# A change to a kernel

A Trainium2 kernel in Tile for eight cores. Each change is traced through the code before it is run; then its result is given, and at the end why.

## The inputs

From the reference program:

~~~python
D_MODEL = 1024
BATCH = 1
SEQ = 1024
DEPTH = 2
EXPAND = 2
D_INNER = EXPAND * D_MODEL
N_HEADS = 8
HEAD_QK = D_MODEL // N_HEADS
HEAD_V = D_INNER // N_HEADS
QK_W = N_HEADS * HEAD_QK
CONV_K = 4
CHUNK = 64
NORM_EPS = 1e-6
N_MIXERS = 2
N_GDN = (DEPTH + 1) // 2
N_MLSTM = DEPTH // 2
GDN_IN = 2 * QK_W + 2 * D_INNER + 2 * N_HEADS
MLSTM_IN = 2 * QK_W + 3 * D_INNER + 2 * N_HEADS
kernel_name = 'hybrid_gdn_mlstm_interleaved'
_drawn_inputs = setup_float32
def setup_float32(seed: int = 0) -> dict:
    key = jax.random.key(0)
    ks = jax.random.split(key, 16)
    nrm = jax.random.normal
    x = nrm(ks[0], (BATCH, SEQ, D_MODEL), jnp.float32)
    norm_w = 1.0 + 0.02 * nrm(ks[1], (DEPTH, D_MODEL), jnp.float32)
    final_norm_w = 1.0 + 0.02 * nrm(ks[2], (D_MODEL,), jnp.float32)
    gdn_w_in = nrm(ks[3], (N_GDN, D_MODEL, GDN_IN), jnp.float32) * D_MODEL ** -0.5
    gdn_conv_w = nrm(ks[4], (N_GDN, CONV_K, 2 * QK_W + D_INNER), jnp.float32) * CONV_K ** -0.5
    gdn_a_log = jnp.log(jax.random.uniform(ks[5], (N_GDN, N_HEADS), jnp.float32, 1.0, 16.0))
    dt = jnp.exp(jax.random.uniform(ks[6], (N_GDN, N_HEADS), jnp.float32, jnp.log(1e-3), jnp.log(1e-1)))
    gdn_dt_bias = dt + jnp.log(-jnp.expm1(-dt))
    gdn_norm_w = 1.0 + 0.02 * nrm(ks[7], (N_GDN, HEAD_V), jnp.float32)
    gdn_w_out = nrm(ks[8], (N_GDN, D_INNER, D_MODEL), jnp.float32) * D_INNER ** -0.5
    mlstm_w_in = nrm(ks[9], (N_MLSTM, D_MODEL, MLSTM_IN), jnp.float32) * D_MODEL ** -0.5
    mlstm_conv_w = nrm(ks[10], (N_MLSTM, CONV_K, 2 * QK_W), jnp.float32) * CONV_K ** -0.5
    mlstm_i_bias = 0.1 * nrm(ks[11], (N_MLSTM, N_HEADS), jnp.float32)
    mlstm_f_bias = jnp.linspace(3.0, 6.0, N_HEADS, dtype=jnp.float32)[None, :] + 0.1 * nrm(ks[12], (N_MLSTM, N_HEADS), jnp.float32)
    mlstm_norm_w = 1.0 + 0.02 * nrm(ks[13], (N_MLSTM, HEAD_V), jnp.float32)
    mlstm_w_out = nrm(ks[14], (N_MLSTM, D_INNER, D_MODEL), jnp.float32) * D_INNER ** -0.5
    return {'x': x, 'norm_w': norm_w, 'final_norm_w': final_norm_w,
            'gdn_w_in': gdn_w_in, 'gdn_conv_w': gdn_conv_w, 'gdn_a_log': gdn_a_log, 'gdn_dt_bias': gdn_dt_bias,
            'gdn_norm_w': gdn_norm_w, 'gdn_w_out': gdn_w_out,
            'mlstm_w_in': mlstm_w_in, 'mlstm_conv_w': mlstm_conv_w, 'mlstm_i_bias': mlstm_i_bias,
            'mlstm_f_bias': mlstm_f_bias, 'mlstm_norm_w': mlstm_norm_w, 'mlstm_w_out': mlstm_w_out}
def setup_float32(seed=0):
    import zlib
    import numpy as np
    out = dict(_drawn_inputs(seed))
    spreads = {}
    factors = {'final_norm_w': 7.719, 'gdn_norm_w': 5.015, 'mlstm_i_bias': 64.0, 'mlstm_norm_w': 33.368}
    for name, (base, spread) in spreads.items():
        noise = np.random.default_rng([zlib.crc32(name.encode()), seed]).standard_normal(out[name].shape)
        drawn = base * np.exp(spread * noise) if base else spread * noise
        out[name] = __import__('jax').numpy.asarray(drawn.astype(out[name].dtype))
    for name, factor in factors.items():
        out[name] = (out[name] * factor).astype(out[name].dtype)
    return out
def setup_inputs():
    return {k: jnp.asarray(v).astype(jnp.bfloat16) for k, v in setup_float32(0).items()}
~~~

## The kernel

This version passes the check below.

~~~python
from concourse import mybir
import concourse.bass as bass
import numpy as np
import ml_dtypes
BF = mybir.dt.bfloat16
F32 = mybir.dt.float32
I32 = mybir.dt.int32
ACT = mybir.ActivationFunctionType
OP = mybir.AluOpType
LV = [1, 2, 4, 8, 16, 32, 64]
EPS = 1e-6
QS = 128.0 ** -0.5
LN2 = 0.6931471805599453
def input_shard_spec():
    return {}
def _consts():
    ident = np.eye(128, dtype=np.float32)
    masks = np.zeros((128, 7, 64), np.float32)
    i = np.arange(128)
    for l, b in enumerate(LV):
        c = np.arange(64)
        masks[:, l, :] = ((i[:, None] // (2 * b)) == (c[None, :] // b)) & (((i[:, None] // b) % 2) == 1)
    cb = np.concatenate([ident, masks.reshape(128, 448)], 1).astype(ml_dtypes.bfloat16)
    U = np.triu(np.ones((128, 128), np.float32))
    PS = (i[:, None] % 64 == i[None, :] % 64).astype(np.float32)
    PS4 = (i[:, None] % 32 == i[None, :] % 32).astype(np.float32)
    cf = np.concatenate([ident, U, PS, PS4], 1).astype(np.float32)
    return cb, cf
def kernel(tc, ins, outs):
    nc = tc.nc
    G = [list(range(8))]
    V, S, P, T = nc.vector, nc.scalar, nc.gpsimd, nc.tensor
    cbn, cfn = _consts()
    cb_d = nc.inline_tensor(cbn, name="cb_d")
    cf_d = nc.inline_tensor(cfn, name="cf_d")
    pid = nc.sync.partition_id()
    with tc.sbuf_pool(name="k", bufs=1) as kp, tc.sbuf_pool(name="w", bufs=2) as wp, \
            tc.psum_pool(name="ps", bufs=1) as pp_, \
            tc.block(schedule_with_timeline_sim=True):
        def pj(shape=(128, 512), dt=F32, name="pj"):
            return pp_.tile(list(shape), dt, name=name, tag="pj", bufs=2)
        def pjo(c, shape):
            return pj(shape) if c % 2 == 1 else pp_.tile(list(shape), F32, name="pjo", tag="o")
        def mm(shape, dt=F32, name="mm"):
            return pp_.tile(list(shape), dt, name=name, tag="mm", bufs=1)
        def iv(shape, dt=F32, name="iv"):
            return pp_.tile(list(shape), dt, name=name, tag="iv", bufs=2)
        def ob(shape, dt=F32, name="ob"):
            return pp_.tile(list(shape), dt, name=name, tag="ob", bufs=1)
        def act(out, in_, f, bias=0.0, scale=1.0, accum_out=None):
            return S.activation(out=out, in_=in_, func=f, bias=bias, scale=scale, accum_out=accum_out)
        x = ins["x"]
        xth = [kp.tile([128, 4, 1024], BF, name=f"xt{h}", tag="xt", bufs=1) for h in range(2)]
        xt = [xth[c // 4][:, c % 4, :] for c in range(8)]
        w1d = ins["gdn_w_in"][0].rearrange("(k p) n -> p k n", p=128)
        w2d = ins["mlstm_w_in"][0].rearrange("(k p) n -> p k n", p=128)
        w1qkv = kp.tile([128, 8, 512], BF, name="w1qkv", tag="w1qkv")
        w1z = kp.tile([128, 8, 256], BF, name="w1z")
        w1g = kp.tile([128, 8, 2], BF, name="w1g")
        w2z = kp.tile([128, 8, 258], BF, name="w2z")
        w2qk = kp.tile([128, 8, 256], BF, name="w2qk")
        wo1 = [kp.tile([128, 4, 1024], BF, name=f"wo1{i}", tag="wo", bufs=4) for i in range(4)]
        cb = kp.tile([128, 576], BF, name="cb")
        cf = kp.tile([128, 512], F32, name="cf")
        rowsA = kp.tile([16, 128], BF, name="rowsA")
        nwb = kp.tile([128, 2, 256], BF, name="nwb")
        rowsB = kp.tile([24, 128], BF, name="rowsB")
        grow = kp.tile([1, 4], BF, name="grow")
        frow = kp.tile([128, 512], BF, name="frow")
        frow4 = kp.tile([128, 256], BF, name="frow4")
        xr = [kp.tile([128, 512], BF, name=f"xr{h}") for h in range(2)]
        D = nc.sync.dma_start
        S.dma_start(out=cb[:], in_=cb_d[:, :])
        for c in range(4):
            D(out=xt[c], in_=x[0, c * 128:(c + 1) * 128, :])
        P.dma_start(out=rowsA[0:16, :], in_=ins["norm_w"].rearrange("l (k p) -> (l k) p", p=128))
        cw1 = ins["gdn_conv_w"][0]
        cw2 = ins["mlstm_conv_w"][0]
        for n, key in enumerate(("gdn_a_log", "gdn_dt_bias", "mlstm_i_bias", "mlstm_f_bias")):
            D(out=grow[:, n:n + 1], in_=ins[key][0:1, bass.ds(pid, 1)])
        def qk_cols(w, m):
            return w.rearrange("p k (a m i) -> p k a m i", a=2, m=2)[:, :, :, m, :]
        for m in (1, 0):
            for a in range(2):
                D(out=qk_cols(w1qkv[:, :, 0:256], m)[:, :, a, :], in_=w1d[:, :, bass.ds(pid * 128 + (m * 1024 + a * 64), 64)])
        with nc.allow_non_contiguous_dma(reason="gate columns"):
            D(out=w1g[:, :, 0:1], in_=w1d[:, :, bass.ds(pid + 6144, 1)], allow_slow_non_contiguous=True)
            D(out=w1g[:, :, 1:2], in_=w1d[:, :, bass.ds(pid + 6152, 1)], allow_slow_non_contiguous=True)
        D(out=cf[:], in_=cf_d[:, :])
        for m in range(2):
            D(out=rowsB[0:8, 64 * m:64 * m + 64],
              in_=cw1[:, bass.ds(pid * 128 + m * 1024, 128)].rearrange("t (a i) -> a t i", a=2))
        D(out=rowsB[8:16, :], in_=cw1[:, bass.ds(pid * 256 + 2048, 256)].rearrange("t (m c) -> m t c", m=2))
        for m in range(2):
            D(out=rowsB[16:24, 64 * m:64 * m + 64],
              in_=cw2[:, bass.ds(pid * 128 + m * 1024, 128)].rearrange("t (a i) -> a t i", a=2))
        D(out=w1qkv[:, :, 256:512], in_=w1d[:, :, bass.ds(pid * 256 + 2048, 256)])
        D(out=nwb[:, 0, :], in_=ins["gdn_norm_w"][0].partition_broadcast(128))
        D(out=nwb[:, 1, :], in_=ins["mlstm_norm_w"][0].partition_broadcast(128))
        D(out=w1z[:], in_=w1d[:, :, bass.ds(pid * 256 + 4096, 256)])
        for c in range(4, 8):
            D(out=xt[c], in_=x[0, c * 128:(c + 1) * 128, :])
        for ch in range(2):
            D(out=xr[0][64 * ch:64 * ch + 64, :],
              in_=x[0, :, ch * 512:(ch + 1) * 512][bass.ds(pid * 64, 64), :])
        for ch in range(4):
            for q in range(2):
                D(out=xr[1][32 * ch:32 * ch + 32, q * 256:(q + 1) * 256],
                  in_=x[0, :, ch * 256:(ch + 1) * 256][bass.ds(pid * 32 + (512 + q * 256), 32), :])
        wod1 = ins["gdn_w_out"][0].rearrange("(k p) n -> p k n", p=128)
        wod2 = ins["mlstm_w_out"][0].rearrange("(k p) n -> p k n", p=128)
        for kk in range(4):
            D(out=wo1[kk][:], in_=wod1[:, 4 * kk:4 * kk + 4, :])
        for m in range(2):
            for a in range(2):
                D(out=qk_cols(w2qk[:], m)[:, :, a, :], in_=w2d[:, :, bass.ds(pid * 128 + (m * 1024 + a * 64), 64)])
        D(out=w2z[:, :, 0:256], in_=w2d[:, :, bass.ds(pid * 256 + 6144, 256)])
        with nc.allow_non_contiguous_dma(reason="gate columns"):
            D(out=w2z[:, :, 256:257], in_=w2d[:, :, bass.ds(pid + 8192, 1)], allow_slow_non_contiguous=True)
            D(out=w2z[:, :, 257:258], in_=w2d[:, :, bass.ds(pid + 8200, 1)], allow_slow_non_contiguous=True)
        fw = ins["final_norm_w"]
        for ch in range(2):
            D(out=frow[64 * ch:64 * ch + 64, :],
              in_=fw[ch * 512:(ch + 1) * 512].partition_broadcast(64))
        for ch in range(4):
            D(out=frow4[32 * ch:32 * ch + 32, :],
              in_=fw[ch * 256:(ch + 1) * 256].partition_broadcast(32))
        ident = cb[:, 0:128]
        masks = cb[:, 128:576]
        identf = cf[:, 0:128]
        U = cf[:, 128:256]
        PS = cf[:, 256:384]
        PS4 = cf[:, 384:512]
        ones = kp.tile([128, 1], BF, name="ones")
        onesf = kp.tile([128, 128], F32, name="onesf")
        lnc = kp.tile([128, 1], F32, name="lnc")
        V.memset(ones[:], 1.0)
        V.memset(onesf[:], 1.0)
        V.memset(lnc[:], float(np.log(0.25 * QS)))
        epsc = kp.tile([128, 1], F32, name="epsc")
        V.memset(epsc[:], EPS)
        Xb = []
        for l in range(7):
            t = kp.tile([128, 512], BF, name=f"Xb{l}")
            P.tensor_copy(out=t[:].rearrange("p (c i) -> p c i", c=4), in_=ident.unsqueeze(1).broadcast_to([128, 4, 128]))
            Xb.append(t)
        Sg = kp.tile([128, 5, 256], BF, name="Sg")
        V.memset(Sg[:, 0, :], 0.0)
        Sm = kp.tile([128, 3, 257], BF, name="Sm")
        P.memset(Sm[:, 0, :], 0.0)
        vaug = [kp.tile([128, 4, 257], BF, name=f"vaug{h}") for h in range(2)]
        for h in range(2):
            P.memset(vaug[h][:, :, 256:257], 1.0)
        mcar = kp.tile([1, 1], F32, name="mcar")
        V.memset(mcar[:], 0.0)
        uid = [0]
        def sm(n, dt=F32):
            uid[0] += 1
            return kp.tile([128, n], dt, name=f"sm{uid[0]}")
        def tt(out, a, b, op, e=None):
            (e or V).tensor_tensor(out=out, in0=a, in1=b, op=op)
        def ts(out, a, s1, s2, o0, o1, e=None):
            (e or V).tensor_scalar(out=out, in0=a, scalar1=s1, scalar2=s2, op0=o0, op1=o1)
        def stt(out, a, s, b, o0, o1, accum_out=None):
            V.scalar_tensor_tensor(out=out, in0=a, scalar=s, in1=b, op0=o0, op1=o1, accum_out=accum_out)
        def seed(y, xin):
            V.tensor_scalar(out=y.bitcast(I32), in0=xin.bitcast(I32), scalar1=-0.5, scalar2=1597463007.0,
                            op0=OP.mult, op1=OP.add)
        def rsqrt(xin, n, steps=2):
            y, a = sm(n), sm(n)
            seed(y[:], xin)
            for _ in range(steps):
                stt(a[:], y[:], -0.5, y[:], OP.mult, OP.mult)
                tt(a[:], a[:], xin, OP.mult)
                stt(y[:], a[:], 1.5, y[:], OP.add, OP.mult)
            return y[:]
        def s1(tag):
            return wp.tile([128, 1], F32, name=tag, tag=tag, bufs=3)
        def rsqrt1(xin):
            y, xh = s1("ry"), s1("rx")
            seed(y[:], xin)
            V.tensor_scalar(out=xh[:], in0=xin, scalar1=-0.5, scalar2=None, op0=OP.mult)
            for it in range(2):
                a, y2 = s1(f"ra{it}"), s1(f"rb{it}")
                ts(a[:], y[:], xh[:], y[:], OP.mult, OP.mult)
                ts(y2[:], a[:], 1.5, y[:], OP.add, OP.mult)
                y = y2
            return y[:]
        def warm(n, lhsT, rhs, tag):
            pd = pp_.tile([128, 512], F32, name="warm", tag=tag)
            for _ in range(n):
                T.matmul(pd[:, 0:rhs.shape[-1]], lhsT, rhs, start=True, stop=True)
        def log1pexp_negabs(y, n):
            ab, u, l, e, p = sm(n), sm(n), sm(n), sm(n), sm(n)
            stt(ab[:], y, -1.0, y, OP.mult, OP.min)
            act(u[:], ab[:], ACT.Exp)
            ts(l[:], u[:], LN2 - 1.0, 1.0, OP.mult, OP.add)
            tt(l[:], l[:], u[:], OP.mult)
            for _ in range(2):
                act(e[:], l[:], ACT.Exp, scale=-1.0)
                stt(p[:], u[:], 1.0, e[:], OP.add, OP.mult)
                stt(l[:], l[:], -1.0, p[:], OP.add, OP.add)
            return l[:]
        warm(16, Sg[:, 0, 0:128], Sg[:, 0, :], "o")
        colsA = kp.tile([128, 16], F32, name="colsA")
        colsB = kp.tile([128, 24], F32, name="colsB")
        prA = mm([128, 16], BF)
        T.transpose(prA[:], rowsA[:], ident[0:16, 0:16])
        V.tensor_copy(out=colsA[:], in_=prA[:])
        onesrow = kp.tile([1, 128], BF, name="onesrow")
        V.memset(onesrow[:], 1.0)
        P.tensor_scalar(out=nwb[:, 0, :], in0=nwb[:, 0, :], scalar1=0.5, scalar2=0.0, op0=OP.mult, op1=OP.add)
        P.tensor_scalar(out=nwb[:, 1, :], in0=nwb[:, 1, :], scalar1=0.25, scalar2=0.0, op0=OP.mult, op1=OP.add)
        dg = kp.tile([128, 24, 64], BF, name="dg")
        def gate_consts():
            pg = mm([128, 4])
            T.matmul(pg[:], onesrow[:], grow[:], start=True, stop=True)
            V.tensor_copy(out=gb[:], in_=pg[:])
            act(nea[:], gb[:, 0:1], ACT.Exp)
            V.tensor_scalar(out=nea[:], in0=nea[:], scalar1=-1.0, scalar2=None, op0=OP.mult)
        def conv_consts():
            prB = mm([128, 24], BF)
            T.transpose(prB[:], rowsB[:], ident[0:24, 0:24])
            V.tensor_copy(out=colsB[:], in_=prB[:])
            for n in range(24):
                P.tensor_scalar(out=dg[:, n, :], in0=PS[:, 0:64], scalar1=colsB[:, n:n + 1], scalar2=0.0, op0=OP.mult, op1=OP.add)
        gb = kp.tile([128, 4], F32, name="gb")
        nea = kp.tile([128, 1], F32, name="nea")
        W2 = {}
        def load2():
            w2vo = kp.tile([128, 8, 512], BF, name="w2vo")
            W2["vo"] = w2vo
            D(out=w2vo[:, :, 0:256], in_=w2d[:, :, bass.ds(pid * 256 + 2048, 256)])
            D(out=w2vo[:, :, 256:512], in_=w2d[:, :, bass.ds(pid * 256 + 4096, 256)])
        W2["wo"] = [None] * 4
        def load_wo2(kk, tag, bufs, gate=None):
            W2["wo"][kk] = kp.tile([128, 4, 1024], BF, name=f"wo2{kk}", tag=tag, bufs=bufs)
            if gate is None:
                D(out=W2["wo"][kk][:], in_=wod2[:, 4 * kk:4 * kk + 4, :])
            else:
                with tc.issue_after(gate.ins):
                    D(out=W2["wo"][kk][:], in_=wod2[:, 4 * kk:4 * kk + 4, :])
        hT1 = kp.tile([128, 8, 1024], BF, name="hT1")
        rbs, r4s, rhs_ = [], [], []
        def x_stage(hf):
            ssq = sm(4)
            def sumsq(c):
                h = wp.tile([128, 1024], BF, name="hx", tag=("dif", "vT")[c % 2], bufs=1)
                if c == 1 or (c == 3 and hf == 1):
                    stt(h[:], xt[4 * hf + c], 1.0, xt[4 * hf + c], OP.mult, OP.mult, accum_out=ssq[:, c:c + 1])
                else:
                    act(h[:], xt[4 * hf + c], ACT.Square, accum_out=ssq[:, c:c + 1])
            for c in range(3):
                sumsq(c)
            for k2 in range(4):
                ph = (iv if hf == 0 and k2 >= 2 else pj)([128, 2, 512], BF)
                for k1 in range(2):
                    k = 2 * k2 + k1
                    for c in range(4):
                        T.transpose(ph[:, k1, c * 128:(c + 1) * 128], xt[4 * hf + c][:, k * 128:(k + 1) * 128], ident)
                for k1 in range(2):
                    k = 2 * k2 + k1
                    o = hT1[:, k, hf * 512:(hf + 1) * 512]
                    if k1 == 0:
                        ev = S.activation(out=o, in_=ph[:, k1, :], func=ACT.Copy, bias=0.0, scale=colsA[:, k:k + 1])
                    else:
                        V.tensor_scalar(out=o, in0=ph[:, k1, :], scalar1=colsA[:, k:k + 1], scalar2=None, op0=OP.mult)
            with tc.issue_after(ev.ins):
                sumsq(3)
            v = sm(4)
            ts(v[:], ssq[:], 1.0 / 1024, EPS, OP.mult, OP.add)
            r4 = rsqrt(v[:], 4)
            r4s.append(r4)
            rh = sm(4)
            V.tensor_scalar(out=rh[:], in0=r4, scalar1=0.5, scalar2=None, op0=OP.mult)
            rhs_.append(rh)
        def rstd_rows(hf):
            r4 = r4s[hf]
            pr = mm([128, 4, 128])
            for c in range(4):
                T.matmul(pr[:, c, :], r4[:, c:c + 1].to_broadcast([128, 128]), identf, start=True, stop=True)
            rb = wp.tile([128, 512], F32, name="rb", tag="rb", bufs=1)
            S.copy(out=rb[:], in_=pr[:].rearrange("p c i -> p (c i)"))
            rbs.append(rb)
        def conv_silu(pre, m, dgi, outs_):
            pcs = [pj(), pj()]
            for t in range(4):
                for h in range(2):
                    for r in range(2):
                        rs = slice(64 * r, 64 * r + 64)
                        T.matmul(pcs[r][64 * h:64 * h + 64, :], dg[rs, (dgi + h) * 4 + t, :], pre[rs, m + h, t:t + 512],
                                 start=(t == 0), stop=(t == 3), tile_position=(64 * r, 64 * h), skip_group_check=True)
            for r in (1, 0):
                th = wp.tile([128, 512], BF, name="th", tag="th")
                act(th[:], pcs[r][:], ACT.Tanh, scale=0.5)
                stt(outs_[r], th[:], 1.0, pcs[r][:], OP.add, OP.mult)
        pres = [kp.tile([128, n, 515], BF, name=f"pre{i}", tag="pre", bufs=2) for i, n in ((0, 4), (1, 4))]
        def mk_pre(i):
            if i >= 2:
                pres.append(kp.tile([128, 2, 515], BF, name=f"pre{i}", tag="pre", bufs=2))
            if i % 2 == 0:
                P.memset(pres[i][:, :, 0:3], 0.0)
            else:
                V.tensor_copy(out=pres[i][:, :, 0:3], in_=pres[i - 1][:, :, 512:515])
            return pres[i]
        hT2 = [kp.tile([128, 4096], BF, name=f"hT2{h}") for h in range(2)]
        snd = [kp.tile([128, 1024], BF, name=f"snd{h}", tag="snd", bufs=2) for h in range(4)]
        rcv = [kp.tile([128, 1024], BF, name=f"rcv{h}") for h in range(2)] * 2
        h2T = [kp.tile([128, 512], BF, name=f"h2T{h}", tag="h2T", bufs=2) for h in range(2)]
        on = [kp.tile([128, 512], BF, name=f"on{h}", tag="h2T", bufs=2) for h in range(2)]
        og = [hT1[:, 4 * h:4 * h + 4, :].rearrange("p a (b f) -> p (a b) f", b=2) for h in range(2)]
        x1 = [kp.tile([128, 512], F32, name=f"x1{h}") for h in range(2)]
        def gdn(hf, cc):
            hs = slice(hf * 512, hf * 512 + 512)
            qk = wp.tile([128, 2, 512], BF, name="qk", tag="qk")
            vT = wp.tile([128, 2, 512], BF, name="vT", tag="vT", bufs=1)
            def proj1(m):
                pp = pj()
                for k in range(8):
                    T.matmul(pp[:], w1qkv[:, k, m * 128:(m + 1) * 128], hT1[:, k, hs], start=(k == 0), stop=(k == 7))
                tt(pre1[:, m, 3:515], pp[:], rbs[hf][:], OP.mult)
            zs = wp.tile([128, 4, 256], BF, name="zs", tag="zs")
            gt = sm(8)
            gtv = gt[:].rearrange("p (c g) -> p c g", g=2)
            pgt = mm([128, 8])
            for c in range(4):
                for k in range(8):
                    T.matmul(pgt[:, 2 * c:2 * c + 2], hT1[:, k, hf * 512 + c * 128:hf * 512 + (c + 1) * 128], w1g[:, k, :],
                             start=(k == 0), stop=(k == 7))
            tt(gtv, pgt[:].rearrange("p (c g) -> p c g", g=2), r4s[hf].unsqueeze(2).broadcast_to([128, 4, 2]), OP.mult)
            if hf == 0:
                gate_consts()
            rstd_rows(hf)
            if hf == 0:
                conv_consts()
            def zproj():
                for c in range(4):
                    pz = pj([128, 256])
                    for k in range(8):
                        T.matmul(pz[:], hT1[:, k, hf * 512 + c * 128:hf * 512 + (c + 1) * 128], w1z[:, k, :],
                                 start=(k == 0), stop=(k == 7))
                    th = wp.tile([128, 256], BF, name="thz", tag="thz", bufs=1)
                    act(th[:], pz[:], ACT.Tanh, scale=rhs_[hf][:, c:c + 1])
                    stt(zs[:, c, :], th[:], 1.0, pz[:], OP.add, OP.mult)
                    tt(zs[:, c, :], zs[:, c, :], nwb[:, 0, :], OP.mult, P)
            pre1 = mk_pre(hf)
            proj1(1)
            proj1(0)
            y, g, beta = sm(4), sm(4), sm(4)
            V.tensor_scalar(out=y[:], in0=gtv[:, :, 0], scalar1=gb[:, 1:2], scalar2=None, op0=OP.add)
            l = log1pexp_negabs(y[:], 4)
            stt(g[:], y[:], 0.0, l, OP.max, OP.add)
            V.tensor_scalar(out=g[:], in0=g[:], scalar1=nea[:], scalar2=None, op0=OP.mult)
            act(beta[:], gtv[:, :, 1], ACT.Tanh, scale=0.5)
            ts(beta[:], beta[:], 0.5, 0.5, OP.mult, OP.add)
            pgc = mm([128, 8])
            T.matmul(pgc[:, 0:4], U, g[:], start=True, stop=True)
            T.matmul(pgc[:, 4:8], onesf[:], g[:], start=True, stop=True)
            gc = sm(8)
            V.tensor_copy(out=gc[:], in_=pgc[:])
            gtot = gc[:, 4:8]
            ngc, egc, egt, ekd = sm(4), sm(4), sm(4), sm(4)
            V.tensor_scalar(out=ngc[:], in0=gc[:, 0:4], scalar1=-1.0, scalar2=None, op0=OP.mult)
            act(egc[:], gc[:, 0:4], ACT.Exp)
            act(egt[:], gtot, ACT.Exp)
            tt(ekd[:], gtot, gc[:, 0:4], OP.subtract)
            act(ekd[:], ekd[:], ACT.Exp)
            prb = mm([128, 4, 128])
            for c in range(4):
                T.matmul(prb[:, c, :], g[:, c:c + 1].to_broadcast([128, 128]), U, start=True, stop=True)
            egb = wp.tile([128, 512], BF, name="egb", tag="egb", bufs=1)
            act(egb[:], prb[:].rearrange("p c i -> p (c i)"), ACT.Exp)
            E = wp.tile([128, 4, 128], BF, name="E", tag="E", bufs=1)
            dif = wp.tile([128, 4, 128], F32, name="dif", tag="dif", bufs=1)
            for c in range(4):
                V.tensor_scalar(out=dif[:, c, :], in0=prb[:, c, :], scalar1=ngc[:, c:c + 1], scalar2=0.0,
                                op0=OP.add, op1=OP.min)
            act(E[:], dif[:], ACT.Exp)
            P.affine_select(out=E[:], in_=E[:], pattern=[[0, 4], [1, 128]], compare_op=OP.is_ge, fill=0.0,
                            base=0, channel_multiplier=-1)
            conv_silu(pre1, 0, 0, [qk[:, 0, :], qk[:, 1, :]])
            def ssq_cols(m):
                sq = wp.tile([128, 512], BF, name="sq1", tag="sq1", bufs=1)
                act(sq[:], qk[:, m, :], ACT.Square)
                pq = mm([128, 4])
                for c in range(4):
                    T.matmul(pq[:, c:c + 1], sq[:, c * 128:(c + 1) * 128], ones[:], start=True, stop=True)
                v4 = sm(4)
                ts(v4[:], pq[:], 0.25, EPS, OP.mult, OP.add)
                return rsqrt(v4[:], 4)
            rk = sm(4)
            V.tensor_scalar(out=rk[:], in0=ssq_cols(1), scalar1=0.5, scalar2=None, op0=OP.mult)
            Dc, hb, kbc, kdc = sm(4), sm(4), sm(4), sm(4)
            tt(Dc[:], beta[:], rk[:], OP.mult)
            V.tensor_scalar(out=hb[:], in0=beta[:], scalar1=0.5, scalar2=None, op0=OP.mult)
            tt(kbc[:], Dc[:], egc[:], OP.mult)
            tt(kdc[:], rk[:], ekd[:], OP.mult)
            dm = wp.tile([128, 7, 4, 64], BF, name="dm", tag="dm", bufs=1)
            mk = masks.rearrange("p (l c) -> p l c", l=7)
            for c in range(4):
                P.tensor_scalar(out=dm[:, :, c, :], in0=mk, scalar1=Dc[:, c:c + 1], scalar2=-1.0, op0=OP.mult, op1=OP.mult)
            qg = wp.tile([128, 512], BF, name="qg", tag="qg")
            tt(qg[:], qk[:, 0, :], egb[:], OP.mult)
            AB = wp.tile([128, 4, 2, 128], BF, name="AB", tag="AB")
            for c2 in range(2):
                pk = mm([128, 2, 2, 128])
                for c1 in range(2):
                    c = 2 * c2 + c1
                    T.matmul(pk[:, c1, :, :], qk[:, 1, c * 128:(c + 1) * 128], qk[:, :, c * 128:(c + 1) * 128], start=True, stop=True)
                for c1 in range(2):
                    c = 2 * c2 + c1
                    stt(AB[:, c, :, :], pk[:, c1, :, :], rk[:, c:c + 1],
                        E[:, c, :].unsqueeze(1).broadcast_to([128, 2, 128]), OP.mult, OP.mult)
            yield
            Tm = wp.tile([128, 4, 128], BF, name="Tm", tag="Tm", bufs=1)
            Vm = wp.tile([128, 4, 128], BF, name="Vm", tag="Vm")
            idb = ident.unsqueeze(1).broadcast_to([128, 4, 128])
            P.tensor_copy(out=Tm[:], in_=idb)
            P.tensor_copy(out=Vm[:], in_=idb)
            pA = iv([128, 2, 4, 64], name="pA")
            pB = iv([128, 4, 64], name="pB")
            for l, b in enumerate(LV):
                yield
                ev = lambda t: t.rearrange("p c (n two b) -> p c two n b", two=2, b=b)
                fl = lambda t: t.rearrange("p c i -> p (c i)").rearrange("p (m two b) -> p two m b", two=2, b=b)
                ml = lambda t: t.rearrange("p c (n b) -> p (c n) b", b=b)
                for c in range(4):
                    T.matmul(pA[:, 0, c, :], AB[:, c, 1, :], ev(Tm[:])[:, c, 0], start=True, stop=True)
                xe = Xb[l][:].rearrange("p (m two b) -> p two m b", two=2, b=b)
                tt(xe[:, 0], ml(pA[:, 0]), ml(dm[:, l, :, :]), OP.mult)
                if b != 64:
                    xc = Xb[l][:].rearrange("p (c n two b) -> p c two n b", c=4, two=2, b=b)
                    T.matmul(pB[:], ident, fl(Tm[:])[:, 0], start=True, stop=False, skip_group_check=True)
                    for c in range(4):
                        T.matmul(pB[:, c, :], Vm[:, c, :], xc[:, c, 0], start=False, stop=(c == 3), skip_group_check=True)
                for c in range(4):
                    T.matmul(pA[:, 1, c, :], Xb[l][:, c * 128:(c + 1) * 128], ev(Vm[:])[:, c, 1], start=True, stop=True)
                if b != 64:
                    S.copy(out=fl(Tm[:])[:, 0], in_=ml(pB[:]))
                S.copy(out=fl(Vm[:])[:, 1], in_=ml(pA[:, 1]))
            yield
            for m in (2, 3):
                proj1(m)
            conv_silu(pre1, 2, 2, [vT[:, 0, :], vT[:, 1, :]])
            rq = sm(4)
            V.tensor_scalar(out=rq[:], in0=ssq_cols(0), scalar1=0.5 * QS, scalar2=None, op0=OP.mult)
            vk = wp.tile([128, 4, 384], BF, name="vk", tag="vk")
            vb, kb = vk[:, :, 0:256], vk[:, :, 256:384]
            kd = wp.tile([128, 4, 128], BF, name="kd", tag="kd")
            for c2 in range(2):
                pt = mm([128, 2, 3, 128], BF)
                for c1 in range(2):
                    c = 2 * c2 + c1
                    cs = slice(c * 128, (c + 1) * 128)
                    T.transpose(pt[:, c1, 0, :], qk[:, 1, cs], ident)
                    T.transpose(pt[:, c1, 1, :], vT[:, 0, cs], ident)
                    T.transpose(pt[:, c1, 2, :], vT[:, 1, cs], ident)
                for c1 in range(2):
                    c = 2 * c2 + c1
                    act(kb[:, c, :], pt[:, c1, 0, :], ACT.Copy, scale=kbc[:, c:c + 1])
                    V.tensor_scalar(out=kd[:, c, :], in0=pt[:, c1, 0, :], scalar1=kdc[:, c:c + 1], scalar2=None, op0=OP.mult)
                    act(vb[:, c, :].rearrange("p (b a i) -> p a b i", a=2, b=2), pt[:, c1, 1:3, :].rearrange("p a (b i) -> p a b i", b=2),
                        ACT.Copy, scale=hb[:, c:c + 1])
            uw = wp.tile([128, 4, 384], BF, name="uw", tag="uw", bufs=1)
            MT = wp.tile([128, 4, 128], BF, name="MT", tag="MT", bufs=1)
            for c in range(4):
                pu = iv([128, 384])
                T.matmul(pu[:], Vm[:, c, :], vk[:, c, :], start=True, stop=True)
                S.copy(out=uw[:, c, :], in_=pu[:])
            pM = iv([128, 4, 128])
            for c in range(4):
                T.matmul(pM[:, c, :], uw[:, c, 256:384], kd[:, c, :], start=True, stop=True)
            for c in range(4):
                stt(MT[:, c, :], ident, egt[:, c:c + 1], pM[:, c, :], OP.mult, OP.subtract)
            pw = iv([128, 4, 128])
            for c in range(4):
                T.matmul(pw[:, c, :], kb[:, c, :], Vm[:, c, :], start=True, stop=True)
            nwk = wp.tile([128, 4, 128], BF, name="nwk", tag="nwk")
            S.mul(out=nwk[:], in_=pw[:], mul=-1.0)
            zproj()
            yield
            s2, rqr = sm(4), sm(4)
            stt(s2[:], rq[:], 1.0 / 256, rq[:], OP.mult, OP.mult)
            tt(rqr[:], rq[:], r4s[hf], OP.mult)
            for c in range(4):
                gci = 4 * hf + c
                pS = pp_.tile([128, 256], F32, name="pS", tag="ch")
                T.matmul(pS[:], kd[:, c, :], uw[:, c, 0:256], start=True, stop=False)
                T.matmul(pS[:], MT[:, c, :], Sg[:, gci % 5, :], start=False, stop=True)
                S.copy(out=Sg[:, (gci + 1) % 5, :], in_=pS[:])
            ozs, ss4 = [], sm(4)
            for c in range(4):
                yield
                gci = 4 * hf + c
                pw2 = iv([128, 256], name="pw2")
                T.matmul(pw2[:], Vm[:, c, :], vb[:, c, :], start=True, stop=False)
                T.matmul(pw2[:], nwk[:, c, :], Sg[:, gci % 5, :], start=False, stop=True)
                w = wp.tile([128, 256], BF, name="w", tag="w")
                S.copy(out=w[:], in_=pw2[:])
                po = pp_.tile([128, 256], F32, name="po", tag=("o", "ch")[c % 2])
                T.matmul(po[:], qg[:, c * 128:(c + 1) * 128], Sg[:, gci % 5, :], start=True, stop=False)
                T.matmul(po[:], AB[:, c, 0, :], w[:], start=False, stop=True)
                js = wp.tile([128, 256], BF, name="js", tag="js", bufs=1)
                act(js[:], po[:], ACT.Square, accum_out=ss4[:, c:c + 1])
                oz = wp.tile([128, 256], BF, name="oz", tag="oz", bufs=4)
                tt(oz[:], po[:], zs[:, c, :], OP.mult)
                ozs.append(oz)
            tt(ss4[:], ss4[:], s2[:], OP.mult)
            V.tensor_scalar(out=ss4[:], in0=ss4[:], scalar1=EPS, scalar2=None, op0=OP.add)
            sc = sm(4)
            tt(sc[:], rsqrt(ss4[:], 4), rqr[:], OP.mult)
            for c in range(4):
                oz = ozs[c]
                if c % 2:
                    act(oz[:], oz[:], ACT.Copy, scale=sc[:, c:c + 1])
                else:
                    V.tensor_scalar(out=oz[:], in0=oz[:], scalar1=sc[:, c:c + 1], scalar2=None, op0=OP.mult)
                send_chunk(oz, hf, c)
            yield
            exchange(hf)
            yield
        def send_chunk(oz, xi, c):
            pt = ob([128, 2, 128], BF)
            for e in range(2):
                T.transpose(pt[:, e, :], oz[:, e * 128:(e + 1) * 128], ident)
            cp = S.copy if c % 2 else V.tensor_copy
            if xi % 2 == 0:
                cp(out=snd[xi][:].rearrange("p (r e t) -> p r e t", r=8, e=2)[:, 2 * c:2 * c + 2, :, :],
                   in_=pt[:].rearrange("p e (s t) -> p s e t", s=2))
            else:
                o = qv(snd[xi], xi)[:, c // 2, 4 * (c % 2):4 * (c % 2) + 4]
                cp(out=o, in_=pt[:].rearrange("p e (s t) -> p s e t", s=4))
        def qv(t, xi):
            if xi == 1:
                return t[:].rearrange("p (r q e t) -> p q r e t", q=2, r=8, e=2)
            return t[:].rearrange("p (q r e t) -> p q r e t", q=2, r=8, e=2)
        def exchange(xi, q=None):
            if xi < 3:
                o, i_ = rcv[xi][:], snd[xi][:]
            else:
                o, i_ = rcv[xi][:, q * 512:(q + 1) * 512], snd[xi][:, q * 512:(q + 1) * 512]
            sem = cc.sems[xi if not q else 8]
            n = cc.remote_dma_broadcast_einops(o.rearrange("p (r f) -> p r f", r=8), i_.rearrange("p (r f) -> p r f", r=8),
                                               remote_sem=sem, rearrange="R p S f -> S p R f")
            cc.wait_inc(sem, n, acquire=[o])
        def outproj4(q, wo, xi, py):
            rv = qv(rcv[xi], xi)
            for k in range(16):
                for ch in range(4):
                    T.matmul(py[32 * ch:32 * ch + 32, :], rv[:, q, k // 2, k % 2, :],
                             wo[k // 4][:, k % 4, ch * 256:(ch + 1) * 256],
                             start=(k == 0), stop=(k == 15), tile_position=(0, 32 * ch), skip_group_check=True)
        def sumsq4(xo, ss, q, ps):
            js = wp.tile([128, 512], BF, name="js2", tag="h2", bufs=1)
            act(js[:, 0:256], xo, ACT.Square, accum_out=ss[:, q:q + 1])
        def layer1_out1():
            py = ob([128, 2, 256])
            ss = sm(2)
            for q in range(2):
                outproj4(q, wo1, 1, py[:, q, :])
            for q in range(2):
                xo = x1[1][:, q * 256:(q + 1) * 256]
                tt(xo, py[:, q, :], xr[1][:, q * 256:(q + 1) * 256], OP.add)
                sumsq4(xo, ss, q, ob)
            pp = ob([128, 2])
            T.matmul(pp[:], PS4, ss[:], start=True, stop=True)
            v = sm(2)
            ts(v[:], pp[:], 1.0 / 1024, EPS, OP.mult, OP.add)
            rr = rsqrt(v[:], 2)
            h2 = wp.tile([128, 512], BF, name="h2", tag="h2", bufs=1)
            for q in range(2):
                V.tensor_scalar(out=h2[:, q * 256:(q + 1) * 256], in0=x1[1][:, q * 256:(q + 1) * 256],
                                scalar1=rr[:, q:q + 1], scalar2=None, op0=OP.mult)
            pt = ob([128, 2, 2, 4, 32], BF)
            for q in range(2):
                for j in range(2):
                    T.transpose(pt[:, q, j, :, :].rearrange("p a t -> p (a t)"),
                                h2[:, q * 256 + j * 128:q * 256 + (j + 1) * 128], ident)
            mine = h2T[1][:].rearrange("p (q t a j) -> p q j a t", q=2, t=32, a=4)
            wcol = colsA[:, 8:16].rearrange("p (a j) -> p j a", j=2)
            for q in range(2):
                for j in range(2):
                    tt(mine[:, q, j], pt[:, q, j], wcol[:, j, :].unsqueeze(2).broadcast_to([128, 4, 32]), OP.mult)
            n = cc.remote_dma_broadcast_einops(hT2[1][:].rearrange("p (q r f) -> p q r f", q=2, r=8),
                                               h2T[1][:].rearrange("p (q f) -> p q f", q=2),
                                               remote_sem=cc.sems[5], repeat="R p q f -> S p q R f")
            cc.wait_inc(cc.sems[5], n, acquire=[hT2[1][:]])
        def layer2_out1(q):
            py = (mm if q == 0 else ob)([128, 256])
            outproj4(q, W2["wo"], 3, py[:])
            if q == 0:
                x2s.append(wp.tile([128, 2, 256], F32, name="rb", tag="rb", bufs=1))
            x2 = x2s[0][:, q, :]
            tt(x2, py[:], x1[1][:, q * 256:(q + 1) * 256], OP.add)
            ss = sm(1)
            sumsq4(x2, ss, 0, ob)
            pp = (mm if q == 0 else ob)([128, 1])
            T.matmul(pp[:], PS4, ss[:], start=True, stop=True)
            rr = s1("ry")
            with tc.issue_after(tail[0].ins):
                act(rr[:], pp[:], ACT.Sqrt, bias=epsc[:], scale=1.0 / 1024)
            V.reciprocal(out=rr[:], in_=rr[:])
            o = on[1][:, q * 256:(q + 1) * 256]
            stt(o, x2, rr[:], frow4[:], OP.mult, OP.mult)
            ogq = og[1].rearrange("p a f -> p (a f)")[:, q * 2048:(q + 1) * 2048].rearrange("p (r f) -> p r f", r=8)
            sem = cc.sems[7 + 2 * q]
            n = cc.remote_dma_broadcast_einops(ogq, o, remote_sem=sem, repeat="R p f -> S p R f")
            cc.wait_inc(sem, n, acquire=[ogq])
            for ch in range(4):
                (nc.sync if ch % 2 else nc.scalar).dma_start(
                    out=outs[0][0, 512 + q * 256:512 + (q + 1) * 256, ch * 256:(ch + 1) * 256].rearrange("(r t) n -> t r n", t=32),
                    in_=ogq[32 * ch:32 * ch + 32])
        def outproj(hf, wo, xi, resid, cc):
            py = ob([128, 512])
            for k in range(16):
                for ch in range(2):
                    last = T.matmul(py[64 * ch:64 * ch + 64, :], rcv[xi][:].rearrange("p (r e t) -> p r e t", r=8, e=2)[:, k // 2, k % 2, :],
                             wo[k // 4][:, k % 4, ch * 512:(ch + 1) * 512],
                             start=(k == 0), stop=(k == 15), tile_position=(0, 64 * ch), skip_group_check=True)
            xo = x1[hf]
            tt(xo[:], py[:], resid, OP.add)
            ss = sm(1)
            js = wp.tile([128, 512], BF, name="js2", tag="h2", bufs=1)
            act(js[:], xo[:], ACT.Square, accum_out=ss[:])
            pp = ob([128, 1])
            T.matmul(pp[:], PS, ss[:], start=True, stop=True)
            if tail:
                rr = s1("ry")
                with tc.issue_after(tail[0].ins):
                    act(rr[:], pp[:], ACT.Sqrt, bias=epsc[:], scale=1.0 / 1024)
                V.reciprocal(out=rr[:], in_=rr[:])
                return xo, rr[:], last
            v = sm(1)
            ts(v[:], pp[:], 1.0 / 1024, EPS, OP.mult, OP.add)
            return xo, rsqrt1(v[:]), last
        def gather_h(hf, xo, r, cc):
            h2 = wp.tile([128, 512], BF, name="h2", tag="h2", bufs=1)
            V.tensor_scalar(out=h2[:], in0=xo[:], scalar1=r, scalar2=None, op0=OP.mult)
            pt = ob([128, 4, 2, 64], BF)
            for j in range(4):
                T.transpose(pt[:, j, :, :].rearrange("p a b -> p (a b)"), h2[:, j * 128:(j + 1) * 128], ident)
            mine = h2T[hf][:].rearrange("p (t a j) -> p a j t", a=2, j=4)
            for ch in range(2):
                tt(mine[:, ch], pt[:, :, ch, :], colsA[:, 8 + 4 * ch:12 + 4 * ch].unsqueeze(2).broadcast_to([128, 4, 64]), OP.mult)
            n = cc.remote_dma_broadcast_einops(hT2[hf][:].rearrange("p (r f) -> p r f", r=8), h2T[hf][:],
                                               remote_sem=cc.sems[4 + hf], repeat="R p f -> S p R f")
            cc.wait_inc(cc.sems[4 + hf], n, acquire=[hT2[hf][:]])
        def mlstm(hf, cc):
            hT = hT2[hf][:].rearrange("p (t k) -> p t k", k=8)
            qk = wp.tile([128, 2, 512], BF, name="qk", tag="qk")
            va = vaug[hf]
            gate = wp.tile([128, 4, 256], BF, name="gate", tag="zs")
            gt = sm(8)
            gtv = gt[:].rearrange("p (c g) -> p c g", g=2)
            pgt = mm([128, 8])
            for c in range(4):
                for k in range(8):
                    T.matmul(pgt[:, 2 * c:2 * c + 2], hT[:, c * 128:(c + 1) * 128, k], w2z[:, k, 256:258],
                             start=(k == 0), stop=(k == 7))
            V.tensor_copy(out=gt[:], in_=pgt[:])
            ip, y, lf = sm(4), sm(4), sm(4)
            V.tensor_scalar(out=ip[:], in0=gtv[:, :, 0], scalar1=gb[:, 2:3], scalar2=None, op0=OP.add)
            V.tensor_scalar(out=y[:], in0=gtv[:, :, 1], scalar1=gb[:, 3:4], scalar2=None, op0=OP.add)
            l = log1pexp_negabs(y[:], 4)
            stt(lf[:], y[:], 0.0, l, OP.min, OP.subtract)
            pb = mm([128, 4])
            T.matmul(pb[:], U, lf[:], start=True, stop=False)
            pfx = sm(5)
            if hf == 0:
                V.memset(pfx[:, 0:1], 0.0)
            else:
                V.tensor_copy(out=pfx[:, 0:1], in_=lfc[0][:, 4:5])
            V.tensor_copy(out=pfx[:, 1:5], in_=lf[:])
            for c in range(1, 5):
                tt(pfx[:, c:c + 1], pfx[:, c:c + 1], pfx[:, c - 1:c], OP.add)
            lfc.append(pfx)
            T.matmul(pb[:], onesf[:], pfx[:, 0:4], start=False, stop=True)
            B, a, alnc = sm(4), sm(4), sm(4)
            V.tensor_copy(out=B[:], in_=pb[:])
            tt(a[:], ip[:], B[:], OP.subtract)
            V.tensor_scalar(out=alnc[:], in0=a[:], scalar1=lnc[:], scalar2=None, op0=OP.add)
            pa = mm([4, 128])
            T.matmul(pa[:], a[:], identf, start=True, stop=True)
            rm = wp.tile([4, 128], F32, name="rm", tag="rm", bufs=1)
            ar = wp.tile([4, 128], F32, name="ar", tag="ar", bufs=1)
            V.tensor_copy(out=ar[:], in_=pa[:])
            V.tensor_tensor_scan(out=rm[:], data0=ar[:], data1=ar[:], initial=-3e38, op0=OP.max, op1=OP.max)
            pe = mm([1, 4])
            T.matmul(pe[:], rm[:, 127:128], identf[0:4, 0:4], start=True, stop=True)
            me = kp.tile([1, 5], F32, name=f"me{hf}")
            V.tensor_copy(out=me[:, 0:1], in_=mcar[:])
            V.tensor_copy(out=me[:, 1:5], in_=pe[:])
            for c in range(1, 5):
                tt(me[:, c:c + 1], me[:, c:c + 1], me[:, c - 1:c], OP.max)
            V.tensor_copy(out=mcar[:], in_=me[:, 4:5])
            pmb = mm([128, 12])
            T.matmul(pmb[:, 0:5], onesf[0:1, :], me[:], start=True, stop=True)
            T.matmul(pmb[:, 8:12], rm[:], identf[0:4, 0:4], start=True, stop=True)
            mb = sm(12)
            V.tensor_copy(out=mb[:, 0:5], in_=pmb[:, 0:5])
            V.tensor_copy(out=mb[:, 8:12], in_=pmb[:, 8:12])
            mprev, mend = mb[:, 0:4], mb[:, 1:5]
            wst, wkey, emt, t4 = sm(4), sm(4), sm(4), sm(4)
            tt(t4[:], mprev, mend, OP.subtract)
            act(wst[:], t4[:], ACT.Exp)
            tt(wkey[:], alnc[:], mend, OP.subtract)
            act(wkey[:], wkey[:], ACT.Exp)
            tt(emt[:], mb[:, 8:12], mprev, OP.max)
            tt(emt[:], emt[:], B[:], OP.add)
            act(emt[:], emt[:], ACT.Exp, scale=-1.0)
            prb = mm([128, 4, 128])
            for c in range(4):
                T.matmul(prb[:, c, :], identf[0:4, c:c + 1].to_broadcast([4, 128]), rm[:], start=True, stop=True)
            Mb = wp.tile([128, 4, 128], F32, name="dif", tag="dif", bufs=1)
            for c in range(4):
                V.tensor_scalar(out=Mb[:, c, :], in0=prb[:, c, :], scalar1=mprev[:, c:c + 1], scalar2=None, op0=OP.max)
            Pm = wp.tile([128, 4, 128], BF, name="E", tag="E", bufs=1)
            inter = wp.tile([128, 4, 128], BF, name="egb", tag="egb", bufs=1)
            for c in range(4):
                act(Pm[:, c, :], Mb[:, c, :], ACT.Exp, scale=-1.0, bias=alnc[:, c:c + 1])
                act(inter[:, c, :], Mb[:, c, :], ACT.Exp, scale=-1.0, bias=mprev[:, c:c + 1])
            P.affine_select(out=Pm[:], in_=Pm[:], pattern=[[0, 4], [1, 128]], compare_op=OP.is_ge, fill=0.0,
                            base=0, channel_multiplier=-1)
            for c in range(4):
                pz = pj([128, 256])
                for k in range(8):
                    T.matmul(pz[:], hT[:, c * 128:(c + 1) * 128, k], w2z[:, k, 0:256], start=(k == 0), stop=(k == 7))
                th = wp.tile([128, 256], BF, name="thz", tag="thz", bufs=1)
                act(th[:], pz[:, 0:256], ACT.Tanh, scale=0.5)
                stt(gate[:, c, :], th[:], 1.0, pz[:, 0:256], OP.add, OP.mult)
                tt(gate[:, c, :], gate[:, c, :], nwb[:, 1, :], OP.mult, P)
            yield
            pre2 = mk_pre(2 + hf)
            for m in range(2):
                pp = pj()
                for k in range(8):
                    T.matmul(pp[:], w2qk[:, k, m * 128:(m + 1) * 128], hT[:, :, k], start=(k == 0), stop=(k == 7))
                if m % 2:
                    V.tensor_copy(out=pre2[:, m, 3:515], in_=pp[:])
                else:
                    S.copy(out=pre2[:, m, 3:515], in_=pp[:])
            conv_silu(pre2, 0, 4, [qk[:, 0, :], qk[:, 1, :]])
            qi = wp.tile([128, 512], BF, name="qg", tag="qg")
            tt(qi[:], qk[:, 0, :], inter[:].rearrange("p c i -> p (c i)"), OP.mult)
            pk = mm([128, 4, 128])
            for c in range(4):
                cs = slice(c * 128, (c + 1) * 128)
                T.matmul(pk[:, c, :], qk[:, 1, cs], qk[:, 0, cs], start=True, stop=True)
            AT = wp.tile([128, 4, 128], BF, name="AT", tag="nwk")
            tt(AT[:], pk[:], Pm[:], OP.mult)
            pt = mm([128, 4, 128], BF)
            for c in range(4):
                T.transpose(pt[:, c, :], qk[:, 1, c * 128:(c + 1) * 128], ident)
            kw = wp.tile([128, 4, 128], BF, name="kw", tag="MT", bufs=1)
            for c in range(4):
                if c % 2:
                    act(kw[:, c, :], pt[:, c, :], ACT.Copy, scale=wkey[:, c:c + 1])
                else:
                    V.tensor_scalar(out=kw[:, c, :], in0=pt[:, c, :], scalar1=wkey[:, c:c + 1], scalar2=None, op0=OP.mult)
            late = []
            for c in range(4):
                yield
                pv = pjo(c, [128, 512])
                for k in range(8):
                    T.matmul(pv[:], hT[:, c * 128:(c + 1) * 128, k], W2["vo"][:, k, :], start=(k == 0), stop=(k == 7))
                th = wp.tile([128, 256], BF, name="thz", tag="thz", bufs=1)
                S.copy(out=va[:, c, 0:256], in_=pv[:, 0:256])
                tnh = act(th[:], pv[:, 256:512], ACT.Tanh, scale=0.5)
                if hf == 1 and c == 3:
                    with tc.issue_after(tnh.ins):
                        tail.append(act(s1("rz")[:], ones[:], ACT.Sqrt))
                stt(gate[:, c, :], th[:], 1.0, gate[:, c, :], OP.add, OP.mult)
                gci = 4 * hf + c
                if gci < 7:
                    pS = pp_.tile([128, 257], F32, name="pS2", tag="ch")
                    T.matmul(pS[:], kw[:, c, :], va[:, c, :], start=True, stop=True)
                    stt(Sm[:, (gci + 1) % 3, :], Sm[:, gci % 3, :], wst[:, c:c + 1], pS[:], OP.mult, OP.add)
                po = iv([128, 257], name="po2")
                T.matmul(po[:], qi[:, c * 128:(c + 1) * 128], Sm[:, gci % 3, :], start=True, stop=False)
                T.matmul(po[:], AT[:, c, :], va[:, c, :], start=False, stop=True)
                js, ss, v = wp.tile([128, 256], BF, name="js", tag="js", bufs=1), s1("ss"), s1("sv")
                aq, den = s1("aq"), s1("den")
                act(aq[:], po[:, 256:257], ACT.Abs)
                act(js[:], po[:, 0:256], ACT.Square, accum_out=ss[:])
                ts(den[:], aq[:], emt[:, c:c + 1], 1e18, OP.max, OP.min)
                stt(v[:], den[:], EPS, den[:], OP.mult, OP.mult)
                oz = wp.tile([128, 256], BF, name="oz", tag="oz", bufs=4)
                tt(oz[:], po[:, 0:256], gate[:, c, :], OP.mult)
                if hf == 1 and c >= 2:
                    late.append((c, oz, ss, v))
                    continue
                stt(v[:], ss[:], 1.0 / 256, v[:], OP.mult, OP.add)
                rr = rsqrt1(v[:])
                V.tensor_scalar(out=oz[:], in0=oz[:], scalar1=rr, scalar2=None, op0=OP.mult)
                send_chunk(oz, 2 + hf, c)
                if hf == 1 and c == 1:
                    exchange(3, 0)
            for c, oz, ss, v in late:
                rr = s1("ry")
                with tc.issue_after(tail[0].ins):
                    act(rr[:], ss[:], ACT.Sqrt, bias=v[:], scale=1.0 / 256)
                V.reciprocal(out=rr[:], in_=rr[:])
                V.tensor_scalar(out=oz[:], in0=oz[:], scalar1=rr[:], scalar2=None, op0=OP.mult)
                send_chunk(oz, 2 + hf, c)
            yield
            if hf == 1:
                warm(8, va[:, 3, 0:128], W2["vo"][:, 0, :], "ch")
                warm(8, snd[3][:, 0:128], W2["vo"][:, 0, :], "ch")
            exchange(2) if hf == 0 else exchange(3, 1)
            yield
        lfc = []
        tail, x2s = [], []
        with tc.collective(replica_groups=G, shared_outs=[t[:] for t in rcv[:2]] + [t[:] for t in hT2] + [hT1[:]],
                           sems=10) as cc:
            def adv(g, n=1):
                for _ in range(n):
                    next(g)
            def finish(hf, xo, r):
                stt(on[hf][:], xo[:], r, frow[:], OP.mult, OP.mult)
                n = cc.remote_dma_broadcast_einops(og[hf], on[hf][:], remote_sem=cc.sems[6 + hf],
                                                   repeat="R p f -> S p R f")
                cc.wait_inc(cc.sems[6 + hf], n, acquire=[og[hf]])
                for ch in range(2):
                    nc.sync.dma_start(
                        out=outs[0][0, hf * 512:(hf + 1) * 512, ch * 512:(ch + 1) * 512].rearrange("(r t) n -> t r n", t=64),
                        in_=og[hf][64 * ch:64 * ch + 64])
            x_stage(0)
            g0 = gdn(0, cc)
            adv(g0, 16)
            load2()
            x_stage(1)
            g1 = gdn(1, cc)
            load_wo2(0, "xt", 1)
            adv(g1, 5)
            xo, r, last = outproj(0, wo1, 0, xr[0][:], cc)
            gather_h(0, xo, r, cc)
            adv(g1, 11)
            load_wo2(1, "w1qkv", 1)
            m0 = mlstm(0, cc)
            adv(m0, 1)
            with tc.high_priority():
                layer1_out1()
            scr = kp.tile([1, 8], BF, name="scr")
            gate_ = D(out=scr[:], in_=hT2[1][0:1, 4088:4096])
            load_wo2(2, "wo", 4, gate_)
            load_wo2(3, "wo", 4, gate_)
            adv(m0, 6)
            m1 = mlstm(1, cc)
            adv(m1, 2)
            xo, r, last = outproj(0, W2["wo"], 2, x1[0][:], cc)
            finish(0, xo, r)
            adv(m1, 5)
            layer2_out1(0)
            layer2_out1(1)
~~~

## The check

Each version is built for the chip and then run in the instruction-level simulator with its race detector on. The run must end, and the outputs must be finite and agree with the reference within bounds. A version can fail by a data race, a semaphore race, a deadlock, NaN or inf, wrong values, a read of memory that it has not written, or a refusal by the build. The simulator fills memory that was never written with NaN and refuses most reads of bytes that still belong to an earlier tile. Tile gives a tile its slot at its first write; tiles of one tag take their slots in the order in which the code first writes them, while other ready work may be reordered; a deadlock over slots is found when the kernel is built. The race detector takes semaphore waits and drains, with what follows from them, as order. Queue order serves between TensorE's matmuls and transposes, except in the row-tile case below; on another engine it does not order a compute instruction's write after an earlier compute instruction's read, whatever the distance. It also counts as data races, when nothing orders them, two engines on one PSUM bank and 32-partition quadrant, reads included; two matmuls from different row tiles of one tiling mode into one bank and quadrant; and two Pool instructions in which different Q7 cores both read or both write the same 16 partitions, the cores being counted from each operand's start partition. A wait on an engine's compute instruction covers its earlier compute instructions. Most reads of SBUF or PSUM bytes last written under another tensor's name are refused, padding included.

## Change 1, to the kernel above

~~~diff
--- before.py
+++ after.py
@@ -371,11 +371,8 @@
             egb = wp.tile([128, 512], BF, name="egb", tag="egb", bufs=1)
             act(egb[:], prb[:].rearrange("p c i -> p (c i)"), ACT.Exp)
             E = wp.tile([128, 4, 128], BF, name="E", tag="E", bufs=1)
-            dif = wp.tile([128, 4, 128], F32, name="dif", tag="dif", bufs=1)
-            for c in range(4):
-                V.tensor_scalar(out=dif[:, c, :], in0=prb[:, c, :], scalar1=ngc[:, c:c + 1], scalar2=0.0,
-                                op0=OP.add, op1=OP.min)
-            act(E[:], dif[:], ACT.Exp)
+            for c in range(4):
+                act(E[:, c, :], prb[:, c, :], ACT.Exp, bias=ngc[:, c:c + 1])
             P.affine_select(out=E[:], in_=E[:], pattern=[[0, 4], [1, 128]], compare_op=OP.is_ge, fill=0.0,
                             base=0, channel_multiplier=-1)
             conv_silu(pre1, 0, 0, [qk[:, 0, :], qk[:, 1, :]])
~~~

### Trace

1. The diff has one hunk, in `gdn`.
   - It removes the F32 tile `dif` (`wp`, tag "dif", bufs=1, 2048 bytes per partition).
   - It removes four VectorE `tensor_scalar` ops, which add `ngc` and take the minimum with 0.0, and one 512-wide Exp.
   - It adds four ScalarE Exps of 128 columns, from `prb[:, c, :]` (PSUM, tag "mm", one bank) into `E[:, c, :]` (BF), with bias `ngc[:, c:c + 1]`. No semaphore or index outside these changes.

2. Are the new operands legal?
   - ScalarE may read PSUM. The output is bf16 in SBUF, and the bias is a [128,1] fp32 operand in SBUF, as in `act(Pm[:, c, :], Mb[:, c, :], ACT.Exp, scale=-1.0, bias=alnc[:, c:c + 1])`.
   - `ngc` is written whole by `V.tensor_scalar(out=ngc[:], in0=gc[:, 0:4], scalar1=-1.0, ...)` before these reads.
   - For c=0 the input is columns 0:128, for c=2 it is 256:384, and for c=3 it is 384:512. Together they are 512 fp32, exactly the 2 KiB bank. Legality closes.

3. Does `prb` meet a bank conflict?
   - Its writers are four TensorE matmuls. Its readers are now the `egb` Exp and four more Exps, all on ScalarE. The old VectorE readers are gone.
   - The next "mm" tile is `pq` in `ssq_cols(1)`. Its first write takes the slot only after the release of `prb`, which depends on every accessor. Tile derives the cross-engine waits from these accesses, and a pair on one bank is serialised. No race follows.

4. Does removing `dif` break the tag?
   - Other users of "dif" are `hx` for even c in `x_stage` and `Mb` in `mlstm`. Both allocate and write their own tile first.
   - In `gdn` no later line reads `dif`. One user fewer of a bufs=1 slot removes a wait and adds no cycle. Space does not grow, because `Mb` still sets that slot at 2048 bytes.

5. Is every byte of `E` written before `affine_select`? c=0..3 covers [128, 4, 128] completely, and the Pool op waits on all four through the tile dependency. The two `AB` halves read `E` only after it. This closes.

6. What values do the Exps now produce?
   - `prb[p, c, i]` is the sum of g over tokens 0..i, since its matmul uses `g` broadcast against `U`. `ngc[p, c]` is minus the sum over 0..p. The argument is gc_i - gc_p.
   - g is at most 0, because `nea` is -exp(a_log) and the softplus is positive. At i=p the argument is about 0. At p=0, i=127 it is the full negative decay. These kept entries have i >= p, and there the old minimum changed only rounding around zero.
   - At p=127, i=0 the argument is positive: the magnitude of 127 decays. The old `op1=OP.min` with 0.0 held it to 0, so Exp gave 1.

7. Can that positive argument pass fp32's Exp limit, about 88.7?
   - exp(a_log) is uniform in 1..16. `dt` is log-uniform in 1e-3..1e-1, and `gdn_dt_bias` is its inverse softplus. The projection adds a roughly unit normal, raising the mean softplus to around 1.5 dt.
   - At exp(a_log)=8 and dt=0.01, 127 tokens give about 15, so Exp is about 3e6: finite.
   - At 12 and 0.06 the total is about 137: overflow. At the upper corner, 16 and 0.1, it is near 300.
   - Overflow needs a product exp(a_log)·dt of about 0.45. That takes roughly one head in eight, and each of eight cores holds one head. At least one such head is more likely than not, and the largest of eight chunks per head raises the chance. The exact draws are not printed.

8. Is the inf harmless because it is masked?
   - `P.affine_select(out=E[:], in_=E[:], pattern=[[0, 4], [1, 128]], compare_op=OP.is_ge, fill=0.0, base=0, channel_multiplier=-1)` keeps i - p >= 0 and fills the rest with 0.0. A true selection drops inf without arithmetic, so AB and the outputs would be finite and right.
   - The value is nevertheless written to `E` by ScalarE and read by Pool first. The Trainium skill does not say how the select treats inf. The check counts inf on the way, and masking comes after the write.

9. Could accuracy fail instead? For kept entries the fp32 affine is a single rounding before Exp and the output is bf16 as before. Without the minimum, a diagonal argument may be a tiny positive rounding residue, giving 1 within bf16. Wrong values are not expected.

10. Forecast: order, space, operand rules and kept values all close. The riskiest access is the unclamped Exp on the lower half, where a strongly decaying head reaches inf before `affine_select` clears it. A pass remains possible if every drawn head stays below the limit, or if the discarded inf is tolerated. The likelier result is an inf on the way.

Verdict before the run: it produces NaN or inf (chance of passing: 34 in 100).

### Result

The version produced NaN or inf.

~~~text
concourse.bass_interp.WorkerFailure: Worker process crashed during simulation: 1 (exit code 1), 5 (exit code 1), 7 (exit code 1)
Worker 1 raised bass_rust.NonfiniteError: dt.float32@mm_466_set:[[512, 128], [1, 128]]_acted has 1151 nonfinite elements, 7.025146484375%
(The other workers' errors are in this exception's `raised`, and on stderr.)
~~~

## Trying a fix

Steps 6 to 8 found this: without the minimum, `ngc` plus `prb` overflows Exp where i < p. The 1151 of 16384 elements are 7.025 percent of one [128, 128] slice, with row step 512 as in `prb`. Workers 1, 5 and 7 raised it; the clamp must precede Exp.

~~~diff
--- before.py
+++ after.py
@@ -360,6 +360,5 @@
             V.tensor_copy(out=gc[:], in_=pgc[:])
             gtot = gc[:, 4:8]
-            ngc, egc, egt, ekd = sm(4), sm(4), sm(4), sm(4)
-            V.tensor_scalar(out=ngc[:], in0=gc[:, 0:4], scalar1=-1.0, scalar2=None, op0=OP.mult)
+            egc, egt, ekd = sm(4), sm(4), sm(4)
             act(egc[:], gc[:, 0:4], ACT.Exp)
             act(egt[:], gtot, ACT.Exp)
@@ -373,5 +372,6 @@
             E = wp.tile([128, 4, 128], BF, name="E", tag="E", bufs=1)
             for c in range(4):
-                act(E[:, c, :], prb[:, c, :], ACT.Exp, bias=ngc[:, c:c + 1])
+                act(prb[:, c, :], prb[:, c, :], ACT.Relu, scale=-1.0, bias=gc[:, c:c + 1])
+            act(E[:], prb[:], ACT.Exp, scale=-1.0)
             P.affine_select(out=E[:], in_=E[:], pattern=[[0, 4], [1, 128]], compare_op=OP.is_ge, fill=0.0,
                             base=0, channel_multiplier=-1)
~~~

Relu of gc_p - gc_i, negated by the Exp's scale, equals the old minimum with 0.0, so Exp never exceeds 1. `dif` and its VectorE ops stay gone. The in-place fp32 write to PSUM follows the `egb` read by Tile's dependency, all on ScalarE, and no later matmul accumulates onto it. SBUF space does not grow. The risk left is Relu, not used elsewhere in this kernel, or a changed schedule; both look small. Chance of passing: 88 in 100.

The patched version passed the check.

The run confirms that the Relu's lower bound keeps every activation finite; the patched version was not run on a chip. The patch cures the fault for the check at the price of one more ScalarE pass over each slice: four Relus now precede one Exp over all four slices. "Workers 1, 5 and 7 raised it" goes too far, since only worker 1's error is printed. `Pm` is likewise exponentiated before its select, without a clamp at 0; it passes on these inputs.

## Why change 1 failed

The rule comes from the message: the interpreter raises `NonfiniteError` on an activation's own result, before any later instruction can discard it. Before the change, `op1=OP.min` with 0.0 held every argument at or below 0. How the chip's select treats an inf was not run; if it selects without arithmetic, the entries are replaced before `AB` is formed, and only the checker objects.

On a chip. Only the checker objects to this; by the code and the pages no harm to the result on a chip follows (not run).

The trace in hindsight. The forecast was right, and steps 6 to 8 decided it. One statement is false, without effect on the forecast: step 2 lists columns 0:128, 256:384 and 384:512 and calls them 512 together; they are 384, and the omitted c=1 slice, 128:256, completes the bank. Recounted: the threshold product is 88.7 / (127 × 1.5), about 0.47, and the share of heads above 0.45 is about 0.13. The result settles two open doubts: the draws contain at least one overflowing head, worker 1's, and an inf that is later masked is not tolerated. Although step 8 said that the check counts inf on the way, step 10 left that open. The patched version bears out step 6: with the lower half held at 1 before the select, no activation is non-finite and the values agree with the reference. It does not test step 9, since it clamps the kept entries at 0 as well.

To carry over. When a clamp before an Exp is removed because a later select discards the affected entries, bound the Exp argument over the discarded entries as well, using the input ranges, since the checker tests the activation's own result.
